# A change to a kernel

A Trainium2 kernel in raw Bass. Each change is traced through the code before it is run; then its result is given, and at the end why.

## The inputs

From the reference program:

~~~python
D_MODEL = 1024
BATCH = 1
SEQ = 512
DEPTH = 2
GRID_W = 64
CTX_LEN = 256
HEAD_DIM = 64
GROUP_W = D_MODEL // 4
A_HEADS = GROUP_W // HEAD_DIM
A_KV = A_HEADS // 2
B_HEADS = GROUP_W // HEAD_DIM
B_KV = B_HEADS // 2
F_CH = 64
F_GROUPS = GROUP_W // F_CH
R_HEADS = GROUP_W // HEAD_DIM
MIX_W = 4 * GROUP_W
Q_BLOCK = 128
WINDOW = 128
RET_CHUNK = 128
ROPE_THETA = 10000.0
FF_DIM = -(-8 * D_MODEL // (3 * 256)) * 256
ALPHA = (2.0 * DEPTH) ** 0.25
BETA = (8.0 * DEPTH) ** -0.25
NORM_EPS = 1e-6
NEG_INF = -1e30
F32 = jnp.float32
SPLITS = (A_HEADS * HEAD_DIM, A_KV * HEAD_DIM, A_KV * HEAD_DIM,
          B_HEADS * HEAD_DIM, B_KV * HEAD_DIM, B_KV * HEAD_DIM,
          F_GROUPS * F_CH,
          GROUP_W, GROUP_W, GROUP_W, GROUP_W)
SPLIT_IDX = tuple(int(i) for i in np.cumsum(SPLITS)[:-1])
IN_W = sum(SPLITS)
kernel_name = 'hybrid_parallel_group_dit_block'
_drawn_inputs = setup_inputs
def setup_inputs(seed: int = 0) -> dict:
    key = jax.random.key(seed)
    ks = jax.random.split(key, 20)
    D = D_MODEL
    def nrm(k, shape, s):
        return jax.random.normal(k, shape, F32) * s
    gamma0 = 1.0 - 2.0 ** (-5.0 - jnp.arange(R_HEADS, dtype=F32))
    decay_logit = jnp.log(gamma0 / (1.0 - gamma0))
    return {
        'x': nrm(ks[0], (BATCH, SEQ, D), 1.0),
        'c': nrm(ks[1], (BATCH, D), 1.0),
        'ctx': nrm(ks[2], (BATCH, CTX_LEN, D), 1.0),
        'c_ctx': nrm(ks[3], (D,), 1.0),
        'w_mod': nrm(ks[4], (DEPTH, D, 6 * D), 0.5 * D ** -0.5),
        'b_mod': nrm(ks[5], (DEPTH, 6 * D), 0.02),
        'w_in': nrm(ks[6], (DEPTH, D, IN_W), D ** -0.5),
        'a_q_norm': 1.0 + nrm(ks[7], (DEPTH, HEAD_DIM), 0.02),
        'a_k_norm': 1.0 + nrm(ks[8], (DEPTH, HEAD_DIM), 0.02),
        'b_sink': nrm(ks[9], (DEPTH, B_HEADS), 0.5),
        'f_mix': nrm(ks[10], (DEPTH, F_GROUPS, F_CH, F_CH), F_CH ** -0.5),
        'r_decay': decay_logit[None, None, :] + nrm(ks[11], (DEPTH, 2, R_HEADS), 0.05),
        'r_gn_w': 1.0 + nrm(ks[12], (DEPTH, GROUP_W), 0.02),
        'w_out': nrm(ks[13], (DEPTH, MIX_W, D), BETA * MIX_W ** -0.5),
        'ln1_w': 1.0 + nrm(ks[14], (DEPTH, D), 0.02),
        'ln1_b': nrm(ks[15], (DEPTH, D), 0.02),
        'w_gate_up': nrm(ks[16], (DEPTH, D, 2 * FF_DIM), D ** -0.5),
        'w_down': nrm(ks[17], (DEPTH, FF_DIM, D), BETA * FF_DIM ** -0.5),
        'ln2_w': 1.0 + nrm(ks[18], (DEPTH, D), 0.02),
        'ln2_b': nrm(ks[19], (DEPTH, D), 0.02),
    }
def setup_inputs(seed=0):
    import zlib
    import numpy as np
    out = dict(_drawn_inputs(seed))
    spreads = {}
    factors = {'ctx': 3.921,
     'c_ctx': 2.954,
     'b_mod': 5.306,
     'a_q_norm': 33.922,
     'a_k_norm': 29.09,
     'b_sink': 25.64,
     'r_gn_w': 51.831}
    for name, (base, spread) in spreads.items():
        noise = np.random.default_rng([zlib.crc32(name.encode()), seed]).standard_normal(out[name].shape)
        drawn = base * np.exp(spread * noise) if base else spread * noise
        out[name] = __import__('jax').numpy.asarray(drawn.astype(out[name].dtype))
    for name, factor in factors.items():
        out[name] = (out[name] * factor).astype(out[name].dtype)
    return out
~~~

## The kernel

This version passes the check below. Parts that the changes do not touch are left out, as marked.

~~~python
from contextlib import ExitStack
import numpy as np
import concourse.bass as bass
from concourse import mybir
ALU = mybir.AluOpType
ACT = mybir.ActivationFunctionType
F32 = mybir.dt.float32
R32 = mybir.dt.float32r
AX = mybir.AxisListType.X
P = 128
D = 1024
DEPTH = 2
CTX, SEQ = 256, 512
TOK = CTX + SEQ
NT = TOK // P
CT = CTX // P
HD = 64
FF = 2816
FC = FF // P
HALF = FC // 2
KC = D // P
# ... lines 22 to 25 left out
RING = 8
LAT = list(range(CT, NT))
ALL = list(range(NT))
# ... lines 29 to 43 left out
    for key in order:
# ... lines 45 to 61 left out
    for half, items in FFN_MODS.items():
# ... lines 63 to 70 left out
FFN_WHEN = ffn_plan()
# ... lines 72 to 103 left out
def build(nc, x, c, ctx_in, c_ctx, w_mod, b_mod, w_in, a_q_norm, a_k_norm, b_sink, f_mix, r_decay,
# ... lines 105 to 107 left out
    with stack:
# ... lines 109 to 117 left out
        act_hi = place("act_hi", [P, KC, TOK], R32)
        HI_END = at[0]
        act_lo = place("act_lo", [P, KC, TOK], R32)
# ... lines 121 to 125 left out
        ring_hi = place("ring_hi", [P, RING, 512], R32)
        ring_lo = place("ring_lo", [P, RING, 512], R32)
        PR = at[0]
# ... lines 129 to 166 left out
        hbuf = place("hbuf", [P, 2, D], offset=PR + 48128)
# ... lines 168 to 185 left out
        mod_col = place("mod_col", [P, 4, KC, 2])
# ... lines 187 to 199 left out
        ps = stack.enter_context(nc.psum_tensor("ps", [P, 8, 512], F32))
        sems = {}
        def sem(*name):
            key = "_".join(str(n) for n in name)
            if key not in sems:
                sems[key] = stack.enter_context(nc.semaphore(key))
            return sems[key]
# ... lines 207 to 210 left out
        w_hi, w_ready, ring_used, mod_used = sem("w_hi"), sem("w_ready"), sem("ring_used"), sem("mod_used")
# ... lines 212 to 219 left out
        def tiles_of(l):
            return ALL if l < DEPTH - 1 else LAT
        def block_tiles(l, b):
            return tiles_of(l) if b == 2 else ALL
        def token_parts(l):
            return [(0, 384), (384, 384)] if l < DEPTH - 1 else [(CTX, SEQ)]
# ... lines 226 to 229 left out
        def unit_release_wait(e, u):
            _, n, slots, mods, _ = UNITS[u]
            if n:
                e.wait_ge(w_ready, slots)
# ... lines 234 to 239 left out
        def col_slots(item):
            l, seg, i = item
            b = MOD_BLOCKS[seg][i]
            which = b // 2 if seg == "modA" else b // 2 - 1
            return (mod_col[:, which, 4 * (b % 2):4 * (b % 2) + 4, 0:streams_of(item)],
                    b_col[:, 48 * l + 4 * b:48 * l + 4 * b + 4].unsqueeze(2).to_broadcast([P, 4, streams_of(item)]))
        GATE_NO = {(l, seg, i): 4 * l + 2 * s + i for l in range(DEPTH) for s, seg in enumerate(("modG", "modC")) for i in range(2)}
# ... lines 247 to 255 left out
        def acc_wait(e, l, seg, p, n, nt, last_slot):
            if n == nt - 1:
                e.wait_ge(ring_used, last_slot + 1)
            else:
                need(e, seg + "_acc", l, p * (nt - 1) + n + 1)
        def win_last_slot(l, b):
# ... lines 262 to 267 stand in the diff
                return hs_hi[:, s, :], hs_lo[:, s, :]
            s = ((p - 2) * HALF + j) % 8
            return act_hi[:, s, :], act_lo[:, s, :]
        def hid_slot_wait(e, l, p, j):
            n, depth = (p % 2) * HALF + j, 3 if p < 2 else 8
            if n >= depth:
                m = n - depth
                e.wait_ge(ring_used, dn_slot(l, p - p % 2 + m // HALF, m % HALF) + 1)
            elif p >= 2:
                e.wait_ge(ring_used, SLOT0[(l, "dn1")])
        def attn_pairs(l):
            pairs = []
            for g in "AB":
                for t in tiles_of(l):
                    if t < CT:
                        keys = [0, 1]
                    elif g == "A":
                        keys = ALL
                    else:
                        keys = [0, 1] + [k for k in (t - 1, t, t + 1) if CT <= k < NT]
# ... lines 288 to 291 left out
        def chunks_to(l, i, which=(0, 1, 2)):
            return sum(c in which for pair in attn_pairs(l)[:i] for c in range(chunks(pair)))
        def attn_columns(l):
            return {4 * n + 6: item for n, item in enumerate(FILL[:4])} if l == 0 else {}
        def ret_items(l):
            items = []
            for c in range(2):
                items += [(c, s, True) for s in ALL]
                if l < DEPTH - 1:
                    items += [(c, s, False) for s in range(CT)]
# ... lines 302 to 308 left out
        def ffn_acc(half, n):
            items = FFN_MODS[half]
            return n % 3 if half == (0, 1) else 0 if items[n][1] != "modC" else 1 + items[n][2]
        def ffn_sum_chunk(half, n):
            last = max(f for f in range(HALF) for _, m, _, part in FFN_WHEN[half][f] if m == n and part == 3)
            return last + 3
        def ffn_units_to(half, n):
            return max(u for f in range(HALF) for u, m, _, _ in FFN_WHEN[half][f] if m == n) + 1
        def norm_cols(key):
            return (key[0], "modB") if key[1] == 1 else (key[0] + 1, "modA")
# ... lines 319 to 333 stand in the diff
            nt, blocks = len(tiles_of(l)), [len(block_tiles(l, b)) for b in range(4)]
            n_attn, n_ret, need_ctx = len(attn_pairs(l)), len(ret_items(l)), l < DEPTH - 1
            return {
                "win_acc": sum(blocks) - 4, "gate_silu": 2 * len(token_parts(l)), "wout_acc": 2 * (nt - 1), "dn_acc": 4 * (nt - 1),
                "pre_ready": sum(blocks), "post_ready": sum(blocks), "qk_T": sum(blocks),
                "qk_read": sum(blocks), "ssq_ready": NT, "rms_sd": NT, "qkw_in": 32 if l == 0 else 48, "qkw_set": 1,
# ... lines 340 to 343 left out
                "g_done": 1, "g_ready": 1, "ab_done": nt, "ab_ready": nt, "four_done": 4 if need_ctx else 2,
# ... lines 345 to 347 left out
                "gn_var": 2, "gn_sd_ready": 2, "y_ready": 2, "y_hi": 2, "y_lo": 2, "norm_in": 64, "silu_ready": 2 * HALF, "hid_ready": 2 * HALF,
                "hid_hi": 4 * HALF, "hid_split": 4 * HALF, "wout_read": 2 * nt, "dn_read": 4 * nt,
            }[name]
        def need(e, name, l, n):
            before = NORMS[:NORMS.index(l)] if isinstance(l, tuple) else range(l)
            e.wait_ge(sem(name), n + sum(signals(name, k) for k in before))
        block = stack.enter_context(nc.Block())
        @block.sync
        def _(sp):
# ... lines 357 to 377 left out
            for l, seg in ORDER:
# ... lines 379 to 395 left out
                elif seg[:3] == "win":
                    first = int(seg == "win2")
# ... lines 398 to 422 left out
            for n, t in enumerate(LAT):
                sp.wait_ge(sem("x_ready"), n + 1)
                sp.dma_start(out[0, (t - CT) * P:(t - CT + 1) * P, :], X[:, t, :]).then_inc(sem("out_sent"), 16)
            sp.wait_ge(sem("out_sent"), 16 * len(LAT))
        @block.gpsimd
        def _(pool):
            def split(g, par, j, n_hi):
                nc.gpsimd.tensor_scalar(ring_hi[:, g % RING, :], stage[:, par, j * 512:(j + 1) * 512], 1.0, 0.0,
                                        ALU.mult, ALU.add).then_inc(w_hi, 1)
                pool.wait_ge(w_hi, n_hi)
                nc.gpsimd.tensor_tensor(ring_lo[:, g % RING, :], stage[:, par, j * 512:(j + 1) * 512],
                                        ring_hi[:, g % RING, :].bitcast(F32), ALU.subtract).then_inc(w_ready, 1)
            def attention(l):
                pairs = attn_pairs(l)
                for i, (g, t, b, _) in enumerate(pairs):
                    ch, c = 2 * "AB".index(g) + b, slice(t * P, (t + 1) * P)
# ... lines 439 to 464 stand in the diff
                        if g0 >= RING:
# ... lines 466 to 473 stand in the diff
            def product(o, a_hi, a_lo, b_hi, b_lo, first, last):
                nc.tensor.matmul(o, a_hi, b_hi, start=first, stop=False)
                nc.tensor.matmul(o, a_hi, b_lo, start=False, stop=False)
                return nc.tensor.matmul(o, a_lo, b_hi, start=False, stop=last)
# ... lines 478 to 543 left out
            def transposes(key, n):
                need(pe, "xn_ready", key, n + 1)
                if n > 0:
                    need(pe, "h_ready", key, n)
                    if shared_modulation(key, n - 1):
                        nt = len(tiles_of(key[0]))
                        need(pe, "h_half", key, signals("h_half", key) - (nt - n))
                for k in range(KC):
                    mm = nc.tensor.transpose(ps[:, 6 + k // 4, (k % 4) * P:(k % 4 + 1) * P], xn[:, n % 2, k * P:(k + 1) * P],
                                             ident[:, :])
                mm.then_inc(sem("xn_T"), 1)
            def project(l):
                g = SLOT0[(l, "win")]
                key = (l - 1, 2)
                tp = [0]
                def tpose(b, n, t):
                    nc_ = {0: 3, 1: 3, 2: 4, 3: 2}[b]
                    need(pe, "post_ready", l, pre_count(l, b, n))
                    if tp[0] >= 2:
                        need(pe, "qk_read", l, tp[0] - 1)
                    for k in range(nc_):
                        src = post[:, tp[0] % 2, k * P:(k + 1) * P]
# ... lines 566 to 581 stand in the diff
                                    need(pe, "pre_ready", l, pre_count(l, b - 1, pb.index(t)))
                                else:
                                    pb = block_tiles(l, b - 2)
                                    need(pe, "pre_ready", l, pre_count(l, b - 2, pb.index(t)))
                            s = slice(t * P, (t + 1) * P)
                            mm = product(ps[:, t, :], act_hi[:, j, s], act_lo[:, j, s],
                                         ring_hi[:, g % RING, :], ring_lo[:, g % RING, :], j == 0, j == KC - 1)
                            if n == len(tiles) - 1:
                                mm.then_inc(ring_used, 1)
                            elif j == KC - 1:
                                mm.then_inc(sem("win_acc"), 1)
# ... lines 593 to 604 left out
                for j in range(4):
                    pe.wait_ge(w_ready, g + 1)
# ... lines 607 to 614 left out
                    mm.then_inc(ring_used, 1)
# ... lines 616 to 618 left out
            def attention(l):
# ... lines 620 to 624 left out
                def scores(i):
# ... lines 626 to 640 left out
                    last = [None, None]
# ... lines 642 to 653 left out
                    last[0].then_inc(sem("scores_a_ready"), 1)
                    last[1].then_inc(sem("scores_b_ready"), 1)
# ... lines 656 to 762 left out
            def retention(l):
                items = ret_items(l)
                per = len(items) // 2
                half = [slice(0, HD), slice(HD, P)]
# ... lines 767 to 796 left out
            def mix_out(l):
                tiles = tiles_of(l)
                nt = len(tiles)
# ... lines 800 to 804 left out
                for j in range(8):
                    pe.wait_ge(w_ready, g + 1)
# ... lines 807 to 810 left out
                    for n, t in enumerate(tiles):
# ... lines 812 to 814 left out
                        if n == nt - 1:
                            mm.then_inc(ring_used, 1)
# ... lines 817 to 821 left out
                    elif j == 1:
                        spread(l, 1)
                    elif j == 4:
                        need(pe, "gn_sd_ready", l, 2)
                        mod_gates(l, "modG", 6)
                last_pass(l, key, tiles, "wout", 1, g, 8, lambda j, s: (act_hi[:, j, s], act_lo[:, j, s]), None)
            def last_pass(l, key, tiles, seg, p, g, m, left, ready):
                nt = len(tiles)
                for n, t in enumerate(tiles):
                    s = slice(t * P, (t + 1) * P)
                    if m == 8:
                        need(pe, seg + "_read", l, (p - 1) * nt + n + 1)
                    for j in range(8):
                        if n == 0:
                            pe.wait_ge(w_ready, g + j + 1)
                            if ready:
                                ready(j)
                        a_hi, a_lo = left(j, s)
                        mm = product(ps[:, t, :], a_hi, a_lo, ring_hi[:, (g + j) % RING, :],
                                     ring_lo[:, (g + j) % RING, :], j == 0 and m == 8, j == 7)
                        if n == nt - 1:
# ... lines 843 to 853 stand in the diff
                g0 = SLOT0[(l, seg)]
                f0 = fh * HALF
                def chunk(g, f):
                    bank = 4 * (f % 2)
                    if f >= 2:
                        need(pe, "hid_ready", l, f0 + f - 1)
                    for n, item in enumerate(FFN_MODS[(l, fh)]):
                        if item in COL_NO and ffn_sum_chunk((l, fh), n) == f:
                            pe.wait_ge(ffn_mod_used, ffn_units_to((l, fh), n))
                            column_sums(item, mod_acc_ffn[:, ffn_acc((l, fh), n), :, :], bank + 3, 384 + 16 * (COL_NO[item] % 2))
                    for j in range(4):
                        pe.wait_ge(w_ready, g + j + 1)
                        for q in range(2):
                            k = 2 * j + q
                            for gu in range(2):
                                w = slice(q * 256 + gu * P, q * 256 + (gu + 1) * P)
                                wh, wl = ring_hi[:, (g + j) % RING, w], ring_lo[:, (g + j) % RING, w]
                                for r in range(parts):
                                    o = ps[:, bank + 2 * gu + r, 0:width]
# ... lines 873 to 884 stand in the diff
                    if item in COL_NO and ffn_sum_chunk((l, fh), n) >= HALF:
                        pe.wait_ge(ffn_mod_used, ffn_units_to((l, fh), n))
                        column_sums(item, mod_acc_ffn[:, ffn_acc((l, fh), n), :, :], 6 + COL_NO[item] % 2, 384)
                    elif item in GATE_NO:
                        pe.wait_ge(ffn_mod_used, ffn_units_to((l, fh), n))
                        gate_sums(item, mod_acc_ffn[:, ffn_acc((l, fh), n), :, :], 4 + item[2])
            def down(l, fh):
                tiles = tiles_of(l)
                nt = len(tiles)
                for dh in range(2):
                    p = 2 * fh + dh
                    n_outer = 3 if p == 3 else HALF
                    for j in range(n_outer):
# ... lines 898 to 900 left out
                        pe.wait_ge(w_ready, g + 1)
                        need(pe, "hid_split", l, p * HALF + j + 1)
                        a_hi, a_lo = hid_slot(p, j)
                        for n, t in enumerate(tiles):
                            if j == 0:
                                if dh == 0:
                                    need(pe, "hid_ready", l, (fh + 1) * HALF)
# ... lines 908 to 912 left out
                            if n == nt - 1:
                                mm.then_inc(ring_used, 1)
# ... lines 915 to 922 left out
            nc.tensor.transpose(ps[:, 2, 0:2 * KC], c_row[:, :], ident[0:2 * KC, 0:2 * KC]).then_inc(sem("c_T"), 1)
# ... lines 924 to 951 left out
        def _(act):
# ... lines 953 to 959 left out
            def mod_gates(l, seg, bank):
                for i, b in enumerate(MOD_BLOCKS[seg]):
# ... lines 962 to 965 left out
                                     ACT.Copy).then_inc(gate_read, 1)
            def norm_steps(key, tiles):
                last = key == (DEPTH - 1, 2)
                nt = len(tiles)
# ... lines 970 to 978 stand in the diff
                        stream = 0 if t >= CT else 1
                        if s == 1:
                            need(act, "var1", key, n + 1)
                            a.activation(st[:, t, 14:15], st[:, t, 13:14], ACT.Sqrt, bias=eps[:, :]).then_inc(sem("sd1"), 1)
                        elif s == 2 and not last:
                            need(act, "var2", key, n + 1)
                            a.activation(st[:, t, 31:32], st[:, t, 30:31], ACT.Sqrt, bias=eps[:, :]).then_inc(sem("sd2"), 1)
                        elif s == 3 and not last:
                            need(act, "scale2", key, n + 1)
                            if n >= 2:
                                need(act, "xn_T", key, n - 1)
                            a.activation(xn[:, n % 2, :], X[:, t, :], ACT.Identity, bias=st[:, t, 33:34],
                                         scale=st[:, t, 32:33]).then_inc(sem("xn_ready"), 1)
                        elif s == 4 and not last:
                            need(act, "xn_T", key, n + 1)
                            if n >= 2:
                                wait_low(act, key, n - 2)
                            for k in range(4 if shared_modulation(key, n) else 0, KC):
                                ins = a.activation(hbuf[:, n % 2, k * P:(k + 1) * P], ps[:, 6 + k // 4, (k % 4) * P:(k % 4 + 1) * P],
                                                   ACT.Identity, bias=mod_col[:, 2 * which, k, stream:stream + 1],
                                                   scale=mod_col[:, 2 * which + 1, k, stream:stream + 1])
                            ins.then_inc(sem("h_ready"), 1)
                        elif s == 5 and not last:
# ... lines 1002 to 1004 left out
                            a.activation(act_hi[:, :, t * P:(t + 1) * P], hbuf[:, n % 2, :].rearrange("p (k t) -> p k t", k=KC),
                                         ACT.Copy).then_inc(sem("h_hi"), 1)
            def project(l):
# ... lines 1008 to 1024 left out
                for b in range(4):
# ... lines 1026 to 1033 left out
                    for n, t in enumerate(tiles):
                        if n == len(tiles) - 1:
                            act.wait_ge(ring_used, win_last_slot(l, b) + 1)
                        else:
                            need(act, "win_acc", l, sum(len(block_tiles(l, q)) - 1 for q in range(b)) + n + 1)
# ... lines 1039 to 1050 left out
                act.wait_ge(ring_used, win_last_slot(l, 4) + 1)
                for c in range(2):
                    for r, (c0, width) in enumerate(token_parts(l)):
                        a.activation(gate_ret[:, c, c0:c0 + width], ps[:, 2 * c + r, 0:width], ACT.Silu).then_inc(sem("gate_silu"), 1)
# ... lines 1055 to 1123 left out
            def fourier(l):
# ... lines 1125 to 1130 left out
                for n, t in enumerate(tiles):
                    need(act, "ab_done", l, n + 1)
                    a.activation(four_ab[:, t, :], ps[:, n % 4, :], ACT.Copy,
                                 scale=1.0 if t >= CT else (SEQ / CTX) ** 0.5).then_inc(sem("ab_ready"), 1)
# ... lines 1135 to 1149 left out
                for n in range(4 if need_ctx else 2):
                    ch = n % 2
                    if need_ctx and n < 2:
                        a.activation(act_hi[:, 4 + ch, 0:CTX], ps[:, 5, ch * 256:(ch + 1) * 256], ACT.Copy).then_inc(sem("four_hi"), 1)
                    else:
                        a.activation(act_hi[:, 4 + ch, CTX:TOK], ps[:, 6 + ch, :], ACT.Copy).then_inc(sem("four_hi"), 1)
            def group_norm(l, c):
                items = ret_items(l)
                parts = [(slice(CTX, TOK), 4 + 2 * c)] + ([(slice(0, CTX), 5 + 2 * c)] if l < DEPTH - 1 else [])
                live = slice(0 if l < DEPTH - 1 else CTX, TOK)
                need(act, "ret_values", l, len(items) // 2 * (c + 1))
                for cols, bank in parts:
# ... lines 1162 to 1166 left out
                for cols, bank in parts:
# ... lines 1168 to 1171 left out
                for cols, bank in parts:
# ... lines 1173 to 1175 left out
                a.activation(act_hi[:, 6 + c, live], gn_x[:, live], ACT.Copy).then_inc(sem("y_hi"), 1)
            def load_norm(l, w, b):
                act.dma_start(bc[:, 2, :], w[l].partition_broadcast(P)).then_inc(sem("norm_in"), 16)
                act.dma_start(bc[:, 3, :], b[l].partition_broadcast(P)).then_inc(sem("norm_in"), 16)
            def gate_half(l, fh):
# ... lines 1181 to 1192 stand in the diff
                    for n, (_, u, _, (ml, seg, i), part) in enumerate(units):
                        if (units[n - 2][0] if n >= 2 else -1) != done:
                            continue
                        if u >= 2:
                            act.wait_ge(ffn_mod_used, u - 1)
                        b = MOD_BLOCKS[seg][i]
                        src = w_mod[ml, part * 2 * P:(part * 2 + 2) * P, b * 512:(b + 1) * 512]
                        act.dma_start(mod_stage[:, u % 2, :, :], src.rearrange("(k p) c -> p k c", p=P)).then_inc(ffn_mod_in[u % 2], 16)
                if fh == 1:
# ... lines 1202 to 1208 stand in the diff
                need(act, "hid_ready", l, (fh + 1) * HALF)
                for p in (2 * fh, 2 * fh + 1):
                    for j in range(HALF):
                        if p == 0 and j == 3:
# ... lines 1213 to 1215 left out
            act.dma_start(c_row[0:KC, :], c[0].rearrange("(k p) -> k p", p=P)).then_inc(c_in, 16)
            act.dma_start(c_row[KC:2 * KC, :], c_ctx.rearrange("(k p) -> k p", p=P)).then_inc(c_in, 16)
            act.dma_start(b_rows[:, :], b_mod.rearrange("l (k p) -> (l k) p", p=P)).then_inc(sem("b_in"), 16)
            act.dma_start(ident[:, :], tab["ident"]).then_inc(ident_in, 16)
            for i in range(2):
                act.dma_start(X[:, CT + 2 * i:CT + 2 * i + 2, :],
                              x[0, 2 * i * P:(2 * i + 2) * P, :].rearrange("(t p) d -> p t d", p=P)).then_inc(x_in[i], 16)
            act.dma_start(X[:, 0:CT, :], ctx_in[0].rearrange("(t p) d -> p t d", p=P)).then_inc(x_in[2], 16)
# ... lines 1224 to 1230 left out
            a.activation(c_row[:, :], c_row[:, :], ACT.Silu).then_inc(sem("c_row_ready"), 1)
# ... lines 1232 to 1235 left out
            a.activation(c_silu[:, :, :], ps[:, 2, 0:2 * KC].rearrange("p (s k) -> p s k", s=2), ACT.Copy).then_inc(c_ready, 1)
# ... lines 1237 to 1245 left out
            def modulate(k):
                cols, s0 = slice(CTX, TOK), slice(0, CTX)
                a.activation(xnT[:, k, cols], xnT[:, k, cols], ACT.Identity, bias=mod_col[:, 0, k, 0:1], scale=mod_col[:, 1, k, 0:1])
                a.activation(xnT[:, k, s0], xnT[:, k, s0], ACT.Identity, bias=mod_col[:, 0, k, 1:2],
                             scale=mod_col[:, 1, k, 1:2]).then_inc(sem("start_h"), 1)
                act.wait_ge(sem("start_h"), k + 1)
                a.activation(act_hi[:, k, :], xnT[:, k, :], ACT.Copy).then_inc(sem("start_hi"), 1)
# ... lines 1253 to 1275 left out
            act.wait_ge(sem("start_raw_a"), NT)
            act.wait_ge(sem("start_raw_d"), NT)
# ... lines 1278 to 1285 left out
            for l in range(DEPTH):
                tiles = tiles_of(l)
                nt = len(tiles)
# ... lines 1289 to 1318 left out
        def _(dve):
# ... lines 1320 to 1326 left out
            def done(ins, name):
                raised[name] = raised.get(name, 0) + 1
                ins.then_inc(sem(name), 1)
                dve.wait_ge(sem(name), raised[name])
            def low(dst, src, high):
                return v.tensor_tensor(dst, src, high.bitcast(F32), ALU.subtract)
            def residual(l, seg, p, n, t, nt, last_slot, half, fresh):
                acc_wait(dve, l, seg, p, n, nt, last_slot)
# ... lines 1335 to 1337 left out
                cols = slice(half * 512, half * 512 + 512)
                link(v.tensor_tensor(y, y, bc[:, 0 if t >= CT else 1, cols], ALU.mult))
                if fresh:
                    ins = v.scalar_tensor_tensor(X[:, t, cols], X[:, t, cols], ALPHA, y, ALU.mult, ALU.add)
                else:
                    ins = v.tensor_tensor(X[:, t, cols], X[:, t, cols], y, ALU.add)
                done(ins, seg + "_read")
            def half_stats(t, o, h):
                return v.bn_stats(st[:, t, o + 6 * h:o + 6 * h + 6], X[:, t, h * 512:(h + 1) * 512])
            def variance(t, o, signal):
                done(v.bn_aggr(st[:, t, o + 12:o + 14], st[:, t, o:o + 12]), signal)
            def norm_steps(key, tiles, first):
                last = key == (DEPTH - 1, 2)
# ... lines 1351 to 1377 stand in the diff
                            variance(t, 0, "var1")
                        elif s == 1:
                            if first:
                                need(dve, "sd1", key, n + 1)
# ... lines 1382 to 1384 left out
                                link(v.scalar_tensor_tensor(X[:, t, :], X[:, t, :], st[:, t, 12:13], bc[:, 2, :],
                                                            ALU.subtract, ALU.mult))
                                ins = v.scalar_tensor_tensor(X[:, t, :], X[:, t, :], st[:, t, 15:16], bc[:, 3, :],
                                                             ALU.mult, ALU.add)
                                if last:
                                    done(ins, "x_ready")
# ... lines 1391 to 1393 left out
                            link(half_stats(t, 17, 1))
                            variance(t, 17, "var2")
                        elif s == 2 and not last:
                            need(dve, "sd2", key, n + 1)
# ... lines 1398 to 1403 stand in the diff
                    return q[:, 0:256].rearrange("p (a b d) -> p a b d", a=2, b=2)
                def by_key_head(q):
                    return q[:, 0:256].rearrange("p (b a d) -> p a b d", a=2, b=2)
                def rotate(dst, src, heads, grid, t):
                    table = (rope_grid if grid else rope_seq)[:, t - CT, :, :]
# ... lines 1409 to 1411 left out
                    pat = "p (h a s d) -> p h a s d"
                    sw = dict(a=axes, s=2, d=part)
                    t5 = tmp2[:, 0:n].rearrange(pat, **sw)
                    s5 = src.rearrange(pat, **sw)
                    sin = table[:, 1, :].rearrange("p (a s d) -> p a s d", **sw)
                    for s in range(2):
                        ins = v.tensor_tensor(t5[:, :, :, s, :], s5[:, :, :, 1 - s, :],
                                              sin[:, :, s, :].unsqueeze(1).to_broadcast([P, heads, axes, part]), ALU.mult)
                    link(ins)
                    link(v.tensor_tensor(s3, s3, table[:, 0, :].unsqueeze(1).to_broadcast([P, heads, HD]), ALU.mult))
                    if heads == 6:
                        v.tensor_tensor(by_key_head(dst), by_head(src), by_head(tmp2), ALU.add)
                        return v.tensor_tensor(dst[:, 256:384], src[:, 256:384], tmp2[:, 256:384], ALU.add)
                    return v.tensor_tensor(dst, src, tmp2[:, 0:n], ALU.add)
                def arrange(b, n, t):
                    lat = t >= CT
# ... lines 1428 to 1431 left out
                    if b == 0:
# ... lines 1433 to 1440 left out
                        ins = v.tensor_tensor(dst[:, 256:384].rearrange("p (h d) -> p h d", d=HD),
# ... lines 1442 to 1483 left out
            def ffn_terms(half, f):
                for u, n, item, part in FFN_WHEN[half][f]:
                    acc = mod_acc_ffn[:, ffn_acc(half, n), :, :]
                    dve.wait_ge(ffn_mod_in[u % 2], 16 * (u // 2 + 1))
                    if part == 0:
                        for m in range(n):
                            if ffn_acc(half, m) == ffn_acc(half, n):
                                summed_wait(dve, FFN_MODS[half][m])
# ... lines 1492 to 1498 left out
            def attention(l):
# ... lines 1500 to 1520 left out
                def normalize(i):
# ... lines 1522 to 1524 left out
                    v.tensor_tensor(o_nrm[:, i % 2, :], o_raw[:, i % 2, 0:P], o_raw[:, i % 2, P:2 * P],
                                    ALU.mult).then_inc(sem("o_norm"), 1)
# ... lines 1527 to 1576 left out
            def retention(l):
# ... lines 1578 to 1580 left out
                def decays(i):
# ... lines 1582 to 1585 left out
                    for a in range(2):
# ... lines 1587 to 1589 left out
                        else:
                            k = s - CT if lat else s
                            d = strip[c][:, a, 384 - P * k:384 - P * k + n]
                        v.tensor_tensor(decayed[:, i % 2, a, 0:n], ps[:, 2 * (i % 2) + a, 0:n], d,
                                        ALU.mult).then_inc(sem("decayed_ready"), 1)
                def scaled(c):
                    need(dve, "gn_sd_ready", l, c + 1)
                    link(v.reciprocal(gn_sd[:, live], gn_sd[:, live]))
                    link(v.scalar_tensor_tensor(gn_sd[:, live], gate_ret[:, c, live], gn_w[:, c:c + 1], gn_sd[:, live],
                                                ALU.mult, ALU.mult))
                    done(v.tensor_tensor(gn_x[:, live], gn_x[:, live], gn_sd[:, live], ALU.mult), "y_ready")
                def scaled_low(c):
                    need(dve, "y_hi", l, c + 1)
                    done(low(act_lo[:, 6 + c, live], gn_x[:, live], act_hi[:, 6 + c, live]), "y_lo")
# ... lines 1604 to 1606 left out
                    if i == len(items) - 2:
                        scaled(0)
                scaled_low(0)
                scaled(1)
                scaled_low(1)
# ... lines 1612 to 1622 stand in the diff
                    for n, item in enumerate(FFN_MODS[(l, fh)]):
                        if item in COL_NO and ffn_sum_chunk((l, fh), n) == f:
# ... lines 1625 to 1631 stand in the diff
            def down_low(l, fh):
                tiles = tiles_of(l)
                nt = len(tiles)
                cols = slice(0 if l < DEPTH - 1 else CTX, TOK)
                def lows(p, js):
                    for j in js:
                        hi_, lo_ = hid_slot(p, j)
                        need(dve, "hid_hi", l, p * HALF + j + 1)
                        done(low(lo_[:, cols], hid[:, j, cols], hi_[:, cols]), "hid_split")
                p = 2 * fh
                lows(p, range(HALF))
                lows(p + 1, range(2))
                for n, t in enumerate(tiles):
                    residual(l, "dn", p, n, t, nt, dn_slot(l, p, HALF - 1), 0, fh == 0)
                    if fh == 1:
                        link(half_stats(t, 0, 0))
                lows(p + 1, range(2, HALF))
                if fh == 0:
                    for n, t in enumerate(tiles):
                        residual(l, "dn", p + 1, n, t, nt, dn_slot(l, p + 1, HALF - 1), 1, True)
# ... lines 1652 to 1693 left out
            for l in range(DEPTH):
                tiles = tiles_of(l)
                nt = len(tiles)
# ... lines 1697 to 1702 left out
                last = SLOT0[(l, "wout")] + 7
# ... lines 1704 to 1742 left out
~~~

## The check

Each version is built for the chip and then run in the instruction-level simulator with its race detector on. The run must end, and the outputs must be finite and agree with the reference within bounds. A version can fail by a data race, a semaphore race, a deadlock, NaN or inf, wrong values, a read of memory that it has not written, or a refusal by the build. The simulator fills memory that was never written with NaN and refuses most reads of bytes that still belong to an earlier tile.

## Change 1, to the kernel above

~~~diff
--- before.py
+++ after.py
@@ -262,6 +262,15 @@
             return SLOT0[(l, "win")] + (8 * b + 7 if b < 4 else 35)
         def dn_slot(l, p, j):
             return SLOT0[(l, f"dn{p // 2}")] + (p % 2) * HALF + j
+        def gate_banks(l, fh, f):
+            parts, e = len(token_parts(l)), f % 2
+            if (fh, f) == (0, 1):
+                return slice(4, 3 + 2 * parts, 2), slice(5, 4 + 2 * parts, 2)
+            return slice(4 * e, 4 * e + parts), slice(4 * e + 2, 4 * e + 2 + parts)
+        def half_place(l, f, gu, r):
+            if l < DEPTH - 1:
+                return ps[:, 4 + gu + 2 * r if f else 2 * gu + r, 0:384], slice(r * 384, (r + 1) * 384)
+            return ps[:, 4 + gu if f else 2 * gu, r * 256:(r + 1) * 256], slice(CTX + r * 256, CTX + (r + 1) * 256)
         def hid_slot(p, j):
             if p < 2:
                 s = (p * HALF + j) % 3
@@ -319,15 +328,14 @@
         def norm_tiles(key):
             return len(tiles_of(key[0]))
         def wait_low(e, key, n):
-            first = norm_tiles(key) - 2
-            need(e, "act_ready", key, n + 1) if n < first else need(e, "last_ready", key, n - first + 1)
+            need(e, "low_ready", key, n + 1)
         def shared_modulation(key, n):
             return n >= len(tiles_of(key[0])) - 2
         NORMS = [(l, w) for l in range(DEPTH) for w in (1, 2)]
         def signals(name, l):
             if isinstance(l, tuple):
-                if name in ("act_ready", "last_ready"):
-                    return 0 if l == (DEPTH - 1, 2) else 2 if name[0] == "l" else len(tiles_of(l[0])) - 2
+                if name == "low_ready":
+                    return 0 if l == (DEPTH - 1, 2) else len(tiles_of(l[0]))
                 if name == "h_half":
                     return 0 if l == (DEPTH - 1, 2) else 2
                 return len(tiles_of(l[0]))
@@ -439,26 +447,12 @@
                     need(pool, "o_hi", l, i + 1)
                     nc.gpsimd.tensor_tensor(act_lo[:, ch, c], o_nrm[:, i % 2, :], act_hi[:, ch, c].bitcast(F32),
                                             ALU.subtract).then_inc(sem("o_lo"), 1)
-            def norm_low(key, n, t):
-                c = slice(t * P, (t + 1) * P)
-                need(pool, "h_hi", key, n + 1)
-                nc.gpsimd.tensor_tensor(act_lo[:, :, c], hbuf[:, n % 2, :].rearrange("p (k t) -> p k t", k=KC),
-                                        act_hi[:, :, c].bitcast(F32), ALU.subtract).then_inc(sem("act_ready"), 1)
-            norm_before = {(l, "win"): (l - 1, 2) for l in range(1, DEPTH)}
-            norm_before.update({(l, "gu0"): (l, 1) for l in range(DEPTH)})
             for l, seg in ORDER:
                 u0, g0 = UNIT0[(l, seg)], SLOT0[(l, seg)]
                 if seg == "wout":
                     attention(l)
                 if seg in MOD_BLOCKS or seg == "modS":
                     continue
-                lows = []
-                if (l, seg) in norm_before:
-                    key = norm_before[(l, seg)]
-                    tiles = tiles_of(key[0])
-                    lows = [(key, n, t) for n, t in enumerate(tiles[:-2])]
-                    while len(lows) > 1:
-                        norm_low(*lows.pop(0))
                 for n in SEGMENTS[seg]:
                     unit_wait(pool, u0)
                     for j in range(n):
@@ -466,8 +460,6 @@
                             pool.wait_ge(ring_used, g0 - 7)
                         split(g0, u0 % 2, j, g0 + 1)
                         g0 += 1
-                        if lows and j % 2:
-                            norm_low(*lows.pop(0))
                     u0 += 1
         @block.tensor
         def _(pe):
@@ -566,16 +558,29 @@
                         mm = nc.tensor.transpose(ps[:, 6 + tp[0] % 2, k * P:(k + 1) * P], src, ident[:, :])
                     mm.then_inc(sem("qk_T"), 1)
                     tp[0] += 1
-                for b in range(4):
+                if l > 0:
+                    for n, t in enumerate(ALL):
+                        wait_low(pe, key, n)
+                        for j in range(8):
+                            pe.wait_ge(w_ready, g + j + 1)
+                            s = slice(t * P, (t + 1) * P)
+                            mm = product(ps[:, t, :], act_hi[:, j, s], act_lo[:, j, s],
+                                         ring_hi[:, (g + j) % RING, :], ring_lo[:, (g + j) % RING, :], j == 0, j == KC - 1)
+                            if n == NT - 1:
+                                mm.then_inc(ring_used, 1)
+                            elif j == KC - 1:
+                                mm.then_inc(sem("win_acc"), 1)
+                        if 1 <= n < NT - 2:
+                            transposes(key, n + 2)
+                    g += 8
+                for b in range(1 if l else 0, 4):
                     tiles = block_tiles(l, b)
                     for j in range(8):
                         pe.wait_ge(w_ready, g + 1)
                         for n, t in enumerate(tiles):
-                            if l == 0 and b == 0:
+                            if b == 0:
                                 if n == 0:
                                     pe.wait_ge(sem("start_lo"), j + 1)
-                            elif j == 0 and b == 0:
-                                wait_low(pe, key, n)
                             elif j == 0:
                                 pb = block_tiles(l, b - 1)
                                 if t in pb:
@@ -843,11 +848,8 @@
                             mm.then_inc(ring_used, 1)
                         elif j == 7:
                             mm.then_inc(sem(seg + "_acc"), 1)
-                    if n >= 4 and key != (DEPTH - 1, 2):
-                        transposes(key, n - 4)
-                if key != (DEPTH - 1, 2):
-                    for n in range(max(nt - 4, 0), nt):
-                        transposes(key, n)
+                    if n >= 3 and key != (DEPTH - 1, 2):
+                        transposes(key, n - 3)
             def gate_up(l, fh):
                 lo_col, width, parts = (0, 384, 2) if l < DEPTH - 1 else (CTX, 512, 1)
                 seg = f"gu{fh}"
@@ -873,12 +875,35 @@
                                     s = slice(lo_col + r * width, lo_col + (r + 1) * width)
                                     mm = product(o, wh, wl, act_hi[:, k, s], act_lo[:, k, s], k == 0, k == 7)
                         mm.then_inc(ring_used, 1)
+                def half(f, r):
+                    for j in range(4):
+                        g = g0 + 4 * f + j
+                        pe.wait_ge(w_ready, g + 1)
+                        for q in range(2):
+                            k = 2 * j + q
+                            for gu in range(2):
+                                w = slice(q * 256 + gu * P, q * 256 + (gu + 1) * P)
+                                o, s = half_place(l, f, gu, r)
+                                mm = product(o, ring_hi[:, g % RING, w], ring_lo[:, g % RING, w], act_hi[:, k, s], act_lo[:, k, s],
+                                             k == 0, k == 7)
+                        if r:
+                            mm.then_inc(ring_used, 1)
                 if fh == 0:
-                    for n in (len(tiles_of(l)) - 3, len(tiles_of(l)) - 1):
-                        wait_low(pe, (l, 1), n)
+                    key, nt = (l, 1), len(tiles_of(l))
+                    for n in range(nt - 3, nt // 2 + 1):
+                        transposes(key, n)
+                    for f in range(2):
+                        wait_low(pe, key, nt // 2 - 1)
+                        need(pe, "wout_read", l, 2 * nt if f else nt + nt // 2)
+                        half(f, 0)
+                        if nt // 2 + 1 + f < nt:
+                            transposes(key, nt // 2 + 1 + f)
+                    wait_low(pe, key, nt - 1)
+                    for f in range(2):
+                        half(f, 1)
                 else:
                     need(pe, "dn_read", l, 2 * len(tiles_of(l)))
-                for f in range(HALF):
+                for f in range(0 if fh else 2, HALF):
                     chunk(g0 + 4 * f, f)
                 need(pe, "hid_ready", l, f0 + HALF - 1)
                 for n, item in enumerate(FFN_MODS[(l, fh)]):
@@ -970,9 +995,8 @@
                 which = 0 if key[1] != 1 else 1
                 if not last:
                     act.wait_ge(col_read, cols_done(*norm_cols(key)))
-                for step in range(nt + 5):
-                    for s in (5, 3, 4, 2, 1) if step > nt else (5, 4, 3, 2, 1):
-                        n = step - s + 1
+                for step in range(nt + 2):
+                    for s, n in ((3, step - 2), (4, step - 2), (2, step - 1), (5, step - 2), (1, step)):
                         if not 0 <= n < nt:
                             continue
                         t = tiles[n]
@@ -1181,12 +1205,13 @@
                 width, parts = (384, 2) if l < DEPTH - 1 else (512, 1)
                 lo_col = 0 if l < DEPTH - 1 else CTX
                 g0 = SLOT0[(l, f"gu{fh}")]
-                def chunk(e, done, free):
+                def chunk(f, done, free):
+                    e = f % 2
                     act.wait_ge(ring_used, done)
                     if free is not None:
                         need(act, "hid_ready", l, free)
                     ins = a.activation(silu_g[:, e, lo_col:TOK].rearrange("p (r n) -> p r n", r=parts),
-                                       ps[:, 4 * e:4 * e + parts, 0:width], ACT.Silu)
+                                       ps[:, gate_banks(l, fh, f)[0], 0:width], ACT.Silu)
                     ins.then_inc(sem("silu_ready"), 1)
                 units = [(f, *unit) for f in range(HALF) for unit in FFN_WHEN[(l, fh)][f]]
                 def load_mods(done):
@@ -1202,7 +1227,7 @@
                     act.wait_ge(ring_used, g0)
                 load_mods(-1)
                 for f in range(HALF):
-                    chunk(f % 2, g0 + 4 * f + 4, fh * HALF + f - 1 if f >= 2 else None)
+                    chunk(f, g0 + 4 * f + 4, fh * HALF + f - 1 if f >= 2 else None)
                     load_mods(f)
             def down_hi(l, fh):
                 cols = slice(0 if l < DEPTH - 1 else CTX, TOK)
@@ -1351,27 +1376,33 @@
                 which = 0 if key[1] != 1 else 1
                 if not last:
                     dve.wait_ge(col_read, cols_done(*norm_cols(key)))
-                for step in range(len(tiles) + 4):
-                    for s in (4, 2, 1, 0, 3):
+                def low_part(n):
+                    if not last and 0 <= n < len(tiles):
+                        need(dve, "h_hi", key, n + 1)
+                        c = slice(tiles[n] * P, (tiles[n] + 1) * P)
+                        done(low(act_lo[:, :, c], hbuf[:, n % 2, :].rearrange("p (k t) -> p k t", k=KC), act_hi[:, :, c]), "low_ready")
+                def modulate_half(n):
+                    if last or not 0 <= n < len(tiles) or not shared_modulation(key, n):
+                        return
+                    need(dve, "xn_T", key, n + 1)
+                    if n >= 2:
+                        wait_low(dve, key, n - 2)
+                    stream = 0 if tiles[n] >= CT else 1
+                    for k in range(4):
+                        ins = v.tensor_scalar(hbuf[:, n % 2, k * P:(k + 1) * P], ps[:, 6, k * P:(k + 1) * P],
+                                              mod_col[:, 2 * which + 1, k, stream:stream + 1],
+                                              mod_col[:, 2 * which, k, stream:stream + 1], ALU.mult, ALU.add)
+                    done(ins, "h_half")
+                for step in range(len(tiles) + 3):
+                    if step <= len(tiles):
+                        low_part(step - 3)
+                    for s in (2, 1, 0):
                         n = step - s
+                        if s == 1 and step > len(tiles):
+                            low_part(step - 3)
                         if not 0 <= n < len(tiles):
                             continue
                         t = tiles[n]
-                        if s == 4 and not last and n >= len(tiles) - 2:
-                            need(dve, "h_hi", key, n + 1)
-                            c = slice(t * P, (t + 1) * P)
-                            done(low(act_lo[:, :, c], hbuf[:, n % 2, :].rearrange("p (k t) -> p k t", k=KC), act_hi[:, :, c]),
-                                 "last_ready")
-                        if s == 3 and not last and shared_modulation(key, n):
-                            need(dve, "xn_T", key, n + 1)
-                            if n >= 2:
-                                wait_low(dve, key, n - 2)
-                            stream = 0 if t >= CT else 1
-                            for k in range(4):
-                                ins = v.tensor_scalar(hbuf[:, n % 2, k * P:(k + 1) * P], ps[:, 6, k * P:(k + 1) * P],
-                                                      mod_col[:, 2 * which + 1, k, stream:stream + 1],
-                                                      mod_col[:, 2 * which, k, stream:stream + 1], ALU.mult, ALU.add)
-                            done(ins, "h_half")
                         if s == 0 and first:
                             first(n, t)
                             link(half_stats(t, 0, 1))
@@ -1398,6 +1429,7 @@
                             link(v.reciprocal(st[:, t, 32:33], st[:, t, 31:32]))
                             done(v.scalar_tensor_tensor(st[:, t, 33:34], st[:, t, 29:30], -1.0, st[:, t, 32:33],
                                                         ALU.mult, ALU.mult), "scale2")
+                    modulate_half(step - 2)
             def project(l):
                 tp = [0]
                 def by_head(q):
@@ -1612,11 +1644,11 @@
             def up_half(l, fh):
                 width, parts = (384, 2) if l < DEPTH - 1 else (512, 1)
                 lo_col = 0 if l < DEPTH - 1 else CTX
-                def chunk(e, j):
-                    pat = dict(r=parts)
+                def chunk(j):
+                    e, pat = j % 2, dict(r=parts)
                     done(v.tensor_tensor(hid[:, j, lo_col:TOK].rearrange("p (r n) -> p r n", **pat),
                                     silu_g[:, e, lo_col:TOK].rearrange("p (r n) -> p r n", **pat),
-                                    ps[:, 4 * e + 2:4 * e + 2 + parts, 0:width], ALU.mult), "hid_ready")
+                                    ps[:, gate_banks(l, fh, j)[1], 0:width], ALU.mult), "hid_ready")
                 late = []
                 for f in range(HALF):
                     need(dve, "silu_ready", l, fh * HALF + f + 1)
@@ -1625,7 +1657,7 @@
                             read_columns(item, 4 * (f % 2) + 3, 384 + 16 * (COL_NO[item] % 2))
                         elif item in COL_NO and f == HALF - 1 and ffn_sum_chunk((l, fh), n) >= HALF:
                             late.append(item)
-                    chunk(f % 2, f)
+                    chunk(f)
                     ffn_terms((l, fh), f)
                 for item in late:
                     read_columns(item, 6 + COL_NO[item] % 2, 384)
~~~

### Trace

**Step 1. Hunks in order.**
- Helpers: `gate_banks` and `half_place` give PSUM banks and columns for the first two gate/up chunks.
- `wait_low` and `signals`: `act_ready`/`last_ready` become one semaphore, `low_ready`, n+1 per tile.
- Pool: `norm_low` is removed with its `h_hi` wait.
- PE `project`: for l=1 block 0 runs tile-outer over 8 ring slots, with `transposes` inside.
- `last_pass`: transposes lag by 3, not 4, and the tail loop is gone.
- PE `gate_up` fh=0: chunks 0 and 1 run as token halves r=0, r=1.
- ACT `norm_steps`: stage order and step count. ACT and DVE chunks read `gate_banks`.
- DVE `norm_steps`: every low part and `modulate_half`; `up_half` indexing.

**Step 2. Transposes: each tile once?** Layer 0, nt=6: `last_pass` gives n-3 = 0,1,2. For `gu0`, `range(3, 4)` gives 3, then `nt // 2 + 1 + f` gives 4 and 5. For key (0,2), `project` does `transposes(key, n + 2)` for n=1,2,3: 3,4,5. Layer 1, nt=4: `last_pass` gives 0, `range(1, 3)` gives 1,2, f=0 gives 3, f=1 fails 4<4. Each sequence is complete and ascending.

**Step 3. Low parts: each once?** DVE steps run 0..nt+2. Through step nt, `low_part(step - 3)` covers up to nt-3. At nt+1 and nt+2 it sits under `s == 1`, ahead of the `continue`, and covers nt-2 and nt-1. That is nt signals, matching `len(tiles_of(l[0]))`; key (1,2) signals none and returns 0. ACT's last step is nt+1, and `(5, step - 2)` reaches nt-1.

**Step 4. Does ACT/DVE interleaving close a cycle?** DVE step k needs `h_hi` of k-3 and `sd2` of k-2, plus `sd1` of k-1, all from ACT step k-1. ACT step k-1 needs `scale2` of k-3, `var2` of k-2 and `var1` of k-1, all from DVE step k-1. The `h_half` of tile k-3 is from the end of DVE step k-1. ACT's `wait_low` for n-2 at step n+2 is DVE step n+1. No edge points forward.

**Step 5. PE in that chain.** `last_pass` tile 4 is followed by `transposes(1)`: `xn_ready` of 1 is ACT step 3, whose `scale2` comes in DVE step 3 before residual 3, so accumulation through tile 2 suffices. In `gu0`, `half(0, 0)` waits low 2 (DVE step 5), needing transposes 0..2 and residuals of tiles 0..4, all issued. `transposes(4)` needs ACT step 6; DVE step 6 begins with low 3, whose transpose precedes the half. `transposes(5)` needs `h_half` at 2-(6-5)=1, raised at the end of DVE step 6, and `scale2` of 5, which step 7 raises before low 4. The placement under `s == 1` closes that suspected cycle. Layer 1: `transposes(2)` needs DVE step 4, whose low 1 needs transpose 1; transpose 3 needs `h_half` 2-(4-3)=1 from step 4. Both proceed.

**Step 6. `project` l=1 tile-outer.** n=0 waits low 0 and `w_ready` g+1..g+8; Pool can fill all eight because down's last tile released eight. n=1 waits low 1, then transposes 3; n=2 waits low 2 (transpose 2 is done), then 4; n=3 waits low 3, then 5; n=4 and n=5 wait lows 4 and 5. Bank t was read by tile t's residual before its low part. `win_acc` gets 5 and `ring_used` gets 8 on n=5, equal to the old counts, and `win_last_slot` is still base+7. Then `g += 8`. The loop now begins at b=1. The lines 593 to 604 closing a block are left out, so whether block 0 did work there is not visible.

**Step 7. PSUM of the halves, l=0.** f=0: gate banks 0,1, up 2,3; `gate_banks` gives slices (0,2) and (2,4). f=1: `4 + gu + 2 * r` gives gate 4,6 and up 5,7; slices (4,7,2) and (5,8,2) give the same. Are old readers gone? `half(0, 0)` writes 0 and 2 after `wout_read` 6+3=9, tiles 0..2. `half(1, 0)` writes 4 and 5 after 12. `half(1, 1)` writes 6 and 7, the transpose banks, after `wait_low(pe, key, nt - 1)`, and that low follows `h_hi`, thus both modulation halves assuming the s=5 waits in lines 1002 to 1004.

**Step 8. Same for l=1.** f=0 uses banks 0 and 2, f=1 uses 4 and 5, with 256-column halves at 0 and 256. Slices (4,5,2) and (5,6,2) hold one bank. wout used banks 2..5; 4+2=6 frees 2,3 and 8 frees the rest. Does r=1's `k == 0` start spoil r=0? The Trainium skill's PSUM page says a first matmul clears bits and not data; the r=0 group is closed and nothing accumulates there again. Its values survive.

**Step 9. Operand coverage.** r=0 at l=0 reads columns 0..383, tiles 0..2, after low 2; l=1 reads 256..511, tiles 2,3, after low index 1. r=1 follows low nt-1. Ring slots are released only `if r:`, four for f=0 then four for f=1, so ACT's g0+4 and g0+8 mean complete banks. Chunk 2 needs `hid_ready` 1 before reusing 0..3; chunk 3 needs 2 before 4..7. `ffn_sum_chunk` is at least 3, so no column sum belonged to chunks 0 or 1.

**Step 10. Buffers.** Is `hbuf[:, n % 2]` overwritten while low n-2 reads it? ACT and `modulate_half` both wait low n-2. Does bank 6 get refilled early? `transposes` waits `h_ready` and, for shared tiles, `h_half`. `act_lo` of tile t is written after transpose t, issued behind `last_pass` tile t+3, so `last_pass` reads of that column are complete; matmuls finish in program order. A DVE subtraction of an R32 high from `hbuf` has the Pool form's shapes and two SBUF inputs at partition 0.

**Step 11. Removed Pool waits.** Pool's `h_hi` wait guarded only its own low parts. Splits still wait `ring_used` and the stage unit. A hidden DMA leaning on Pool's former delay cannot be seen; no printed line shows one.

**Step 12. Weighing.** No printed line yields a cycle, an unordered access or a wrong column. The riskiest new access is `half(1, 1)` into banks 6 and 7, closed by `wait_low(pe, key, nt - 1)`. The residual doubt is the hidden end of the block loop and stepped PSUM slices with uneven stops. The forecast is a pass.

Verdict before the run: it passes the check (chance of passing: 83 in 100).

### Result

The version passed the check. It also gave the right result on a Trainium2 chip.

## Why change 1 passed

A near version deadlocked:

~~~text
DeadlockException: Deadlock detected!
simulate(): machine quiescent with 26 timeline(s) still parked — deadlock:
  core 0 I-12291: parked on SemWait { wait: SyncWait { sync_type: semaphore, id: 213, ant_name: Some("scale2"), wait_mode: sem_ge_imm, wait_value: Some(2), wait_reg: None }, receive_overhead_ns: 8 }
  core 0 I-14448: parked on SemWait { wait: SyncWait { sync_type: semaphore, id: 214, ant_name: Some("h_hi"), wait_mode: sem_ge_imm, wait_value: Some(1), wait_reg: None }, receive_overhead_ns: 7 }
[cut]
~~~

From that version to this one (the hunks that bear on the fault; 4 others are left out):

~~~diff
--- before.py
+++ after.py
@@ -996,7 +996,6 @@
                 if not last:
                     act.wait_ge(col_read, cols_done(*norm_cols(key)))
-                for step in range(nt + 5):
-                    for s in (5, 3, 4, 2, 1) if step > nt else (5, 4, 3, 2, 1):
-                        n = step - s + 1
+                for step in range(nt + 2):
+                    for s, n in ((3, step - 2), (4, step - 2), (2, step - 1), (5, step - 2), (1, step)):
                         if not 0 <= n < nt:
                             continue
@@ -1378,27 +1377,31 @@
                 if not last:
                     dve.wait_ge(col_read, cols_done(*norm_cols(key)))
-                for step in range(len(tiles) + 4):
-                    if not last:
-                        for n in (step - 4, step - 3):
-                            if 0 <= n < len(tiles) and n == step - (4 if shared_modulation(key, n) else 3):
-                                need(dve, "h_hi", key, n + 1)
-                                c = slice(tiles[n] * P, (tiles[n] + 1) * P)
-                                done(low(act_lo[:, :, c], hbuf[:, n % 2, :].rearrange("p (k t) -> p k t", k=KC), act_hi[:, :, c]),
-                                     "low_ready")
-                    for s in (2, 1, 0, 3):
+                def low_part(n):
+                    if not last and 0 <= n < len(tiles):
+                        need(dve, "h_hi", key, n + 1)
+                        c = slice(tiles[n] * P, (tiles[n] + 1) * P)
+                        done(low(act_lo[:, :, c], hbuf[:, n % 2, :].rearrange("p (k t) -> p k t", k=KC), act_hi[:, :, c]), "low_ready")
+                def modulate_half(n):
+                    if last or not 0 <= n < len(tiles) or not shared_modulation(key, n):
+                        return
+                    need(dve, "xn_T", key, n + 1)
+                    if n >= 2:
+                        wait_low(dve, key, n - 2)
+                    stream = 0 if tiles[n] >= CT else 1
+                    for k in range(4):
+                        ins = v.tensor_scalar(hbuf[:, n % 2, k * P:(k + 1) * P], ps[:, 6, k * P:(k + 1) * P],
+                                              mod_col[:, 2 * which + 1, k, stream:stream + 1],
+                                              mod_col[:, 2 * which, k, stream:stream + 1], ALU.mult, ALU.add)
+                    done(ins, "h_half")
+                for step in range(len(tiles) + 3):
+                    if step <= len(tiles):
+                        low_part(step - 3)
+                    for s in (2, 1, 0):
                         n = step - s
+                        if s == 1 and step > len(tiles):
+                            low_part(step - 3)
                         if not 0 <= n < len(tiles):
                             continue
                         t = tiles[n]
-                        if s == 3 and not last and shared_modulation(key, n):
-                            need(dve, "xn_T", key, n + 1)
-                            if n >= 2:
-                                wait_low(dve, key, n - 2)
-                            stream = 0 if t >= CT else 1
-                            for k in range(4):
-                                ins = v.tensor_scalar(hbuf[:, n % 2, k * P:(k + 1) * P], ps[:, 6, k * P:(k + 1) * P],
-                                                      mod_col[:, 2 * which + 1, k, stream:stream + 1],
-                                                      mod_col[:, 2 * which, k, stream:stream + 1], ALU.mult, ALU.add)
-                            done(ins, "h_half")
                         if s == 0 and first:
                             first(n, t)
~~~

The easiest place to break was the lag between ACT's high part and DVE's low part. In the near version, ACT ran `(5, 4, 3, 2, 1)` with `n = step - s + 1`. Stage 3 of tile 1 (step 3) therefore waited for `scale2` 2 before stage 5 of tile 0 (step 4) could raise `h_hi` 1. DVE took tile 0's low part at the head of step 3, waiting for `h_hi` 1, while its stage 2 for tile 1, which raises `scale2` 2, stood later in that step. Each waited for the other.

The message prints these two waits, values 2 and 1. The first is likely ACT's and the second DVE's, since the engines are not named.

Here `((3, step - 2), (4, step - 2), (2, step - 1), (5, step - 2), (1, step))` puts tile 0's stages 3, 4 and 5 all in ACT step 2. `h_hi` 1 then needs `scale2` 1 and, because stage 2 of tile 1 stands before stage 5, `var2` 2. Both come from DVE step 2, so `low_part(step - 3)` in DVE step 3 can pass. PE supplies `xn_T` 1 with `transposes(key, n - 3)` behind tile 3.

The kernel before the change had the same ACT order, but Pool's `norm_low` waited for the early tiles' `h_hi`, so DVE went on to raise `scale2`. The rule comes from the code: a wait holds what follows it on its engine. The message confirms it.

The trace in hindsight. The forecast was right. Step 4 decided it: the low part at DVE step k needs only ACT step k-1, and ACT step k-1 needs nothing later than DVE step k-1. The near version broke exactly this relation. Step 4's list leaves out one wait: for a shared tile, `modulate_half(step - 2)` at the end of DVE step k waits for `xn_T` of tile k-2, whose `xn_ready` comes from ACT step k. That ACT stage needs `scale2` of tile k-2, which DVE raises earlier in the same step, so no cycle follows.

Step 5 is false where it says "The placement under `s == 1` closes that suspected cycle". Low 4 needs `h_hi` 5 from ACT step 6, which needs `scale2` of tile 4, not of tile 5, and transpose 4 stands before `half(1, 0)`. No cycle exists there in either order.

Step 12 ranked banks 6 and 7 riskiest, though the near run shows the norm pipeline was the tender spot. Step 6 rested on left-out lines for the end of block 0, step 7 on those for the stage 5 waits, and step 11 on unseen DMAs. The result settles these doubts and that of the stepped PSUM slices for this version.

To carry over. When low parts move from a third engine onto one of two engines that already hand tiles back and forth, write out for one early tile which step of each queue raises and awaits every semaphore. The awaited high part must not sit behind a wait for something the new waiter raises later.
